# A change to a kernel

A Trainium2 kernel in raw Bass. Each change is traced through the code before it is run; then its result is given, and at the end why.

## The inputs

From the reference program:

~~~python
D_MODEL = 1024
BATCH = 1
SEQ = 256
DEPTH = 2
HEAD_DIM = 64
N_HEADS_A = 4
N_HEADS_B = 4
N_HEADS_C = 4
N_HEADS_D = 4
N_KV_D = 2
DIFF_DIM = HEAD_DIM // 2
IDX_HEADS = 8
IDX_DIM = 64
TOPK_MAX = 256
WINDOW = 128
BLOCK = 128
D_FF = 4 * D_MODEL
D_PLE = 256
ROPE_THETA = 10000.0
EPS = 1e-6
NEG_INF = -1e30
MIX_WIDTH = (N_HEADS_A + N_HEADS_B + N_HEADS_C + N_HEADS_D) * HEAD_DIM
SPLIT_WIDTHS = (
    N_HEADS_A * HEAD_DIM, N_HEADS_A * HEAD_DIM, N_HEADS_A * HEAD_DIM,
    IDX_HEADS * IDX_DIM, IDX_DIM, IDX_HEADS,
    N_HEADS_B * HEAD_DIM, N_HEADS_B * HEAD_DIM, N_HEADS_B * HEAD_DIM,
    N_HEADS_B,
    N_HEADS_C * HEAD_DIM, N_HEADS_C * HEAD_DIM, N_HEADS_C * HEAD_DIM,
    N_HEADS_D * HEAD_DIM, N_KV_D * HEAD_DIM, N_KV_D * HEAD_DIM,
)
D_IN = sum(SPLIT_WIDTHS)
ATTN_GROUPS = ((128, 1), (512, 4), (2048, 16))
N_GROUPS = len(ATTN_GROUPS)
HEADS_PER_GROUP = 6
N_ATTN_HEADS = N_GROUPS * HEADS_PER_GROUP
ATTN_WIDTH = N_ATTN_HEADS * HEAD_DIM
def setup_inputs(seed=0):
    out = dict(first_inputs(seed))
    for name, value in second_inputs(seed + 1).items():
        if name != "x":
            out[name + "_2"] = value
    return out
def setup_inputs(seed=0):
    import zlib
    import numpy as np
    out = dict(_drawn_inputs(seed))
    spreads = {}
    factors = {'lambda_q2': 5.467,
     'diff_subln': 2.851,
     'norm_pre_mlp': 2.765,
     'norm_post_mlp': 2.983,
     'rel_bias_2': 8.0,
     'b_in_2': 8.0,
     'sinks': 4.735}
    for name, (base, spread) in spreads.items():
        noise = np.random.default_rng([zlib.crc32(name.encode()), seed]).standard_normal(out[name].shape)
        drawn = base * np.exp(spread * noise) if base else spread * noise
        out[name] = __import__('jax').numpy.asarray(drawn.astype(out[name].dtype))
    for name, factor in factors.items():
        out[name] = (out[name] * factor).astype(out[name].dtype)
    return out
~~~

## The kernel

This version passes the check below. Parts that the changes do not touch are left out, as marked.

~~~python
import math
from contextlib import ExitStack
import numpy as np
import concourse.bass as bass
from concourse import mybir
F32 = mybir.dt.float32
F32R = mybir.dt.float32r
BF16 = mybir.dt.bfloat16
I32 = mybir.dt.int32
ALU = mybir.AluOpType
ACT = mybir.ActivationFunctionType
AX = mybir.AxisListType
P = 128
DM = 1024
S = 256
TILES = S // P
DEPTH = 2
KB = DM // P
COLS = 512
UK = 4
UNIT = UK * COLS
RAW = 4
PARTS = 2
HD = 64
EPS = 1e-6
LN_EPS = 1e-5
NEG = -1e30
TAKEN = -3e38
TOPK = 64
ALPHA = (2 * DEPTH) ** 0.25
A_Q, A_K, A_V, A_IQ, A_IK, A_IW = 0, 256, 512, 768, 1280, 1344
B_Q, B_K, B_V, B_F = 1352, 1608, 1864, 2120
C_Q, C_K, C_V = 2124, 2380, 2636
D_Q, D_K, D_V = 2892, 3148, 3276
D_IN = 3404
CH1 = 7
LAST1 = D_IN - 6 * COLS
D_FF = 4096
D_PLE = 256
IDX_HEADS = 8
MIX0 = A_IQ
ATTN_W = 1152
HG = 6
GROUPS = ((128, 1), (512, 4), (2048, 16))
# ... lines 45 to 48 left out
RH, RDV = 4, 512
YA_W = 384
D_FF2 = 2816
FJ = D_FF2 // 256
# ... lines 53 to 58 left out
Q_TURN_C, Q_TURN_D = 1, 5
JOBS2 = [("E", m, pair) for pair in range(HG // 2) for m in range(TILES)]
ATT_UNITS = 8
MIXCOL = {"A": 0, "B": 256, "C": 512, "D": 768}
SCALE = {"A": HD ** -0.5, "B": HD ** -0.5, "C": (HD // 2) ** -0.5, "D": HD ** -0.5, "E": HD ** -0.5}
def job_banks(jobs, q):
    if jobs is JOBS2:
        return sum(2 * (m + 1) for _, m, _ in jobs[:q])
    between = 2 * (q >= Q_TURN_C) + 2 * (q >= Q_TURN_D)
    return sum(m + 1 for _, m, _ in jobs[:q]) + between
def job_end(jobs, q):
    return job_banks(jobs, q) + (2 if jobs is JOBS2 else 1) * (jobs[q][1] + 1)
def split_no(blk, t):
    if blk == 0:
        return t if t <= T_QK else t - (T_MIX - T_QK)
    if t <= T2_QK:
        return t
    return t - (T2_YA - T2_QK) - (0 if t <= T2_RET else T2_YB - T2_RET)
class Tally:
    def __init__(self, sem, per, credit=0, step=1):
        self.sem, self.per, self.credit, self.step = sem, per, credit, step
    def at(self, blk, layer, k):
        base = self.credit + (DEPTH * self.per[0] if blk else 0)
        return layer * (self.per[blk] * self.step) + (k + base) * self.step
def constants():
# ... lines 84 to 86 left out
    tri = (np.arange(S)[:, None] <= np.arange(S)[None, :]).astype(np.float32)
# ... lines 88 to 111 left out
    ok = np.concatenate([np.tile((dist >= 0) & (d <= w) & (d % s == 0), (HG, 1)) for w, s in GROUPS])
# ... lines 113 to 117 left out
def program(nc, a, out):
    bias_rows = nc.dram_tensor("bias_rows", (18, P, 512), F32, kind="Internal").ap()
    with ExitStack() as ctx:
        def sb(name, shape, dt=F32):
            return ctx.enter_context(nc.sbuf_tensor(name, shape, dt))
        def psum(name, shape):
            return ctx.enter_context(nc.psum_tensor(name, shape, F32))
        def sem(name):
            return ctx.enter_context(nc.semaphore(name))
# ... lines 127 to 129 left out
        X = sb("X", [P, TILES, DM])
        XH = sb("XH", [P, KB, S], F32R)
        XL = sb("XL", [P, KB, S], F32R)
        MH = sb("MH", [P, UK, S], F32R)
        ML = sb("ML", [P, UK, S], F32R)
        YH = sb("YH", [P, KB, S], F32R)
        YL = sb("YL", [P, KB, S], F32R)
        gains = sb("gains", [P, 2, DM])
        arena = sb("arena", [P, 17100])
        def room(lo, *dims):
            n = int(np.prod(dims))
            ap = arena[:, lo:lo + n]
            if len(dims) == 1:
                return ap
            names = "abcd"[:len(dims)]
            kw = {names[i]: dims[i] for i in range(1, len(dims))}
            return ap.rearrange(f"p ({' '.join(names)}) -> p {' '.join(names)}", **kw)
        Z = room(0, TILES, D_IN)
        DUP = room(6808, TILES, 384)
        QT = room(7576, 21, S)
        PR = room(12952, 2, 4, S)
        PT = room(15000, 2, TILES, 512)
        RL = room(12952, IDX_HEADS, S)
        RT, RTP = (gains[:].rearrange("p a b -> p (a b)")[:, lo:hi] for lo, hi in ((0, 1152), (1152, 1664)))
        CO = gains[:].rearrange("p a b -> p (a b)")[:, 512:1024].rearrange("p (m h d) -> p m h d", m=TILES, d=HD)
        CB = gains[:].rearrange("p a b -> p (a b)")[:, 1664:1920]
        CS = room(7576, TILES, 4, HD)
        NG = room(10240, TILES, DM)
        H = room(0, TILES, COLS)
        TMP = room(2048, TILES, COLS)
        PP = room(4096, TILES, DM)
        SG = room(8192, TILES, COLS)
        PB = room(14400, TILES, D_PLE)
        ZQK = room(0, TILES, 2 * ATTN_W)
        ZV = room(4608, TILES, ATTN_W)
# ... lines 165 to 167 left out
        YA = room(16128, TILES, YA_W)
        BR = YH, YL
        QK = room(0, TILES, 2048)
        VR = room(4096, TILES, 2048)
        QTR = room(8192, 16, S)
        SCT = room(12288, RH, 384)
        RTR = gains[:].rearrange("p a b -> p (a b)")[:, 0:1024].rearrange("p (a m h d) -> p a m h d", a=2, m=TILES, h=2)
        GZ = room(8192, TILES, COLS)
        SZ = room(9216, TILES, COLS)
        M = room(10240, TILES, DM)
# ... lines 178 to 180 left out
        BIN = swap[:]
        tri = swap[:, 0].rearrange("p (m s) -> p m s", m=TILES)
        causal = swap[:, 1].rearrange("p (m s) -> p m s", m=TILES)
        ident = sb("ident", [P, P])
        identb = sb("identb", [P, P], BF16)
        maskb = sb("maskb", [P, 2, P], BF16)
        amask = sb("amask", [P, TILES, S], BF16)
        decay = sb("decay", [P, RH, 2, P])
        rowsb = decay[0:18].rearrange("p a b c -> p (a b c)")[:, 0:512]
        rowsb_of = lambda g: decay[HG * g:HG * g + HG].rearrange("p a b c -> p (a b c)")[:, 0:512]
# ... lines 191 to 206 left out
        IW = sb("IW", [P, TILES, IDX_HEADS])
        SCO = sb("SCO", [P, S])
        m8 = sb("m8", [P, 8])
        LF = sb("LF", [P, 5, TILES, 4])
        bns = sb("bns", [P, 4, 6])
        bna = sb("bna", [P, 4, 2])
        G = psum("G", [P, 4, 512])
        T = psum("T", [P, 2, 512])
        A = psum("A", [P, 2, 512])
# ... lines 216 to 268 left out
        s_const3 = sem("s_const3")
# ... lines 270 to 275 left out
        s_bvec = sem("s_bvec")
        s_brow = sem("s_brow")
# ... lines 278 to 285 left out
        def _(sp):
            def unit(blk, L, u, src, kb, cols, slot):
                sp.wait_ge(s_lo.sem, s_lo.at(blk, L, u - RAW + 1))
                dst = raw[:, slot, 0:kb * cols].rearrange("p (k n) -> p k n", n=cols)
                return sp.dma_start(dst, src).then_inc(s_raw[slot].sem, 16)
            def rows(w, L, r0, kb, c0, cols):
                return w[bass.ds(L, 1), r0:r0 + kb * P, :][:, :, bass.ds(c0, cols)].rearrange(
                    "l (k p) n -> p (l k) n", p=P)
            def const(dst, src, sem_=s_const):
                sp.dma_start(dst, src).then_inc(sem_, 16)
# ... lines 296 to 345 left out
                def bias_in(c, c0, cols, slot):
                    sp.wait_ge(s_evac.sem, s_evac.at(1, L, c - 1))
                    src = a["b_in_2"][bass.ds(L, 1), :][:, bass.ds(c0, cols)].partition_broadcast(P)
                    sp.dma_start(BIN[:, slot:slot + 1, 0:cols], src).then_inc(s_bin[slot].sem, 16)
                def w_in_chunks(i, u0, c0, col0, chunks=2):
                    for c in range(chunks):
                        for k in range(2):
                            u = 2 * c + k
                            unit(1, L, 4 * i + u0 + u, rows(w, L, 512 * k, UK, i * 1024 + (col0 + c * COLS), COLS),
                                 UK, COLS, (u0 + u) % RAW)
                        bias_in(2 * i + c0 + c, i * 1024 + (col0 + c * COLS), COLS, (c0 + c) % 2)
# ... lines 357 to 380 left out
                def gate_up(j, u, k, slot):
                    sp.wait_ge(s_lo.sem, s_lo.at(1, L, u - RAW + 1))
                    dst = raw[:, slot].rearrange("p (k g n) -> p k g n", k=UK, g=2)
                    for g, wt in enumerate((gate, up)):
                        src = wt[bass.ds(L, 1), 512 * k:512 * k + 512, :][:, :, bass.ds(j * 256, 256)].rearrange(
                            "l (k p) n -> p (l k) n", p=P)
                        sp.dma_start(dst[:, :, g, :], src).then_inc(s_raw[slot].sem, 16)
# ... lines 388 to 406 left out
        def landed(blk, L, i, c):
            o, slot = i + c // RAW, c % RAW
            k = o + 1
            if blk and c >= V_FFN:
                if slot < 2:
                    k = o + 2
                elif c >= UNITS2 - 2:
                    k = o + FJ
                else:
                    k = o * 2 - (2 * (V_FFN // RAW) - 17)
            return s_raw[slot].at(blk, L, k)
        def size(blk, c):
            if blk == 0:
                return UK * LAST1 if c in (12, 13) else 2 * COLS if c in (U_PLE0, U_PLE1) else UNIT
            if c in (12, 13):
                return UK * LAST2
            if c in (V_AP, V_AP + 1):
                return 3 * COLS
            small_unit = c >= UNITS2 - 2 or (c >= V_FFN + 4 and c % RAW < 2)
            return 2 * COLS if small_unit else UNIT
        def logit_set(q, x):
            m = JOBS2[q][1]
            n = (m + 1) * P
            g = G[:, 2 * x:2 * x + 2, :].rearrange("p b s -> p (b s)")
            return g[:, 0:3 * n].rearrange("p (g s) -> p g s", g=3)
        def heads_out(q):
            return T[:, (T2_JOB + job_end(JOBS2, q)) % 2, 0:P]
        def logit(q, u):
            return G[:, 2 * (q % 2) + u % 2, u // 2 * S:(u // 2 + 1) * S]
        def rope(eng, engine, scratch, col, heads, d, tab):
            h = d // 2
            x = Z[:, :, col:col + heads * d].rearrange("p m (h d) -> p m h d", d=d)
            u = scratch[:, 0:TILES * heads * d].rearrange("p (m h d) -> p m h d", m=TILES, d=d)
            sin = lambda a_, b_: sind[:, :, tab + a_:tab + b_].unsqueeze(2).to_broadcast([P, TILES, heads, b_ - a_])
            cos = cosd[:, :, tab:tab + d].unsqueeze(2).to_broadcast([P, TILES, heads, d])
            engine.tensor_tensor(u[:, :, :, 0:h], x[:, :, :, h:d], sin(0, h), ALU.mult)
            engine.tensor_tensor(u[:, :, :, h:d], x[:, :, :, 0:h], sin(h, d), ALU.mult)
            eng.drain()
            engine.tensor_tensor(x, x, cos, ALU.mult)
            eng.drain()
            return engine.tensor_tensor(x, x, u, ALU.add)
        def pair(n):
            return A[:, :, :] if n == 2 else G[:, 2 * n:2 * n + 2, :]
        @block.tensor
        def _(pe):
            def unit(blk, L, i, c, hx, lx, k0, kb, cols, dst, first, last, halves=False):
                hi = whi[:, c % PARTS, 0:kb * cols].rearrange("p (k n) -> p k n", n=cols)
                lo = wlo[:, c % PARTS, 0:kb * cols].rearrange("p (k n) -> p k n", n=cols)
# ... lines 455 to 463 left out
                for k, m in order:
                    mm = nc.tensor.matmul(dst(m), hx[:, k0 + k, m * P:(m + 1) * P], lo[:, k, :],
                                          start=False, stop=last and k == kb - 1)
                    if halves and (k, m) == (kb - 1, 0):
                        mm.then_inc(s_half.sem, 1)
                mm.then_inc(s_used.sem, 1)
            def bank_pair(n, cols=COLS):
                return lambda m: pair(n)[:, m, 0:cols]
            def chunk(blk, L, i, c, group, cols=COLS, hx=XH, lx=XL):
                for k in range(2):
                    unit(blk, L, i, c + k, hx, lx, UK * k, UK, cols, bank_pair(group, cols), k == 0, k == 1)
            def transposes(blk, L, i, t, blocks):
                pe.wait_ge(s_tfree.sem, s_tfree.at(blk, L, 2 * i + t - 1))
                for n, src in enumerate(blocks):
                    tr = nc.tensor.transpose(T[:, t % 2, n * P:(n + 1) * P], src, ident[:])
                tr.then_inc(s_t.sem, 1)
            def both(src, blocks):
                return [src[:, m, b * P:(b + 1) * P] for b in blocks for m in range(TILES)]
            def first_chunk(blk, L, c, t, xh, x, group=0):
                for k, (ready, n) in enumerate(((s_xh, xh), (s_x, x))):
                    pe.wait_ge(ready.sem, ready.at(blk, L, n))
                    turn(blk, L, 0, t + 2 * k, X[:, :, k * COLS:(k + 1) * COLS], UK)
                for k in range(2):
                    pe.wait_ge(s_tfree.sem, s_tfree.at(blk, L, t + 2 + 2 * k))
                    unit(blk, L, 0, c + k, XH, XL, UK * k, UK, COLS, bank_pair(group), k == 0, k == 1)
            def second_chunk(blk, L, c, between, group=0):
                unit(blk, L, 0, c, XH, XL, 0, UK, COLS, bank_pair(group), True, False)
                between()
                unit(blk, L, 0, c + 1, XH, XL, UK, UK, COLS, bank_pair(group), False, True)
            def turn(blk, L, i, t, src, nblocks, per=2):
                for b in range(0, nblocks, per):
                    transposes(blk, L, i, t + b // per, both(src, range(b, min(b + per, nblocks))))
            def job_outputs(blk, L, q, jobs, t0):
                kind, m, x = jobs[q]
                pe.wait_ge(s_tfree.sem, s_tfree.at(blk, L, t0 + job_end(jobs, q)))
                if jobs is JOBS1 and q == 0:
                    pe.wait_ge(s_evac.sem, s_evac.at(0, L, CH1))
                pe.wait_ge(s_o.sem, s_o.at(blk, L, q - 1))
                if kind == "E":
                    for h in range(2):
                        for g in range(3):
                            for kt in range(m + 1):
                                mm = nc.tensor.matmul(heads_out(q)[:, h * HD:(h + 1) * HD],
                                                      PT2[m][:, h, kt, g * P:(g + 1) * P],
                                                      ZV[:, kt, (g * HG + 2 * x + h) * HD:][:, 0:HD],
                                                      start=g == 0 and kt == 0, stop=g == 2 and kt == m)
                    mm.then_inc(s_pv.sem, 1)
                    return
                for u in range(4):
                    for kt in range(m + 1):
                        col = {"A": A_V + u * HD, "B": B_V + u * HD, "D": D_V + u // 2 * HD,
                               "C": C_V + (2 * (u // 2) + x) * HD}[kind]
                        mm = nc.tensor.matmul(A[:, q % 2, u * HD:(u + 1) * HD], PT[:, q % 2, kt, u * P:(u + 1) * P],
                                              Z[:, kt, col:col + HD], start=kt == 0, stop=kt == m)
                mm.then_inc(s_pv.sem, 1)
            def job_turn(blk, L, q, jobs, t0, probs):
                kind, m, _ = jobs[q]
                pe.wait_ge(s_exp.sem, s_exp.at(blk, L, q + 1))
                for kt in range(m + 1):
                    t = t0 + job_banks(jobs, q) + kt
                    transposes(blk, L, 0, t, [probs[:, q % 2, u, kt * P:(kt + 1) * P] for u in range(4)])
            def pair_turn(L, q, kt):
                m = JOBS2[q][1]
                pe.wait_ge(s_exp.sem, s_exp.at(1, L, q + 1))
                pe.wait_ge(s_o.sem, s_o.at(1, L, q))
                for h in range(2):
                    t = T2_JOB + job_banks(JOBS2, q) + 2 * kt + h
                    transposes(1, L, 0, t, [PR2[m][:, h, g, kt * P:(kt + 1) * P] for g in range(3)])
            pe.wait_ge(s_bconst, 48)
            nc.tensor.matmul(T[0:18, 0, :], arena[0:32, 256:274], arena[0:32, 512:1024], start=True, stop=True).then_inc(s_bmm, 1)
            pe.sem_inc(s_used.sem, s_used.credit)
            pe.wait_ge(s_xin, 64)
            pe.wait_ge(s_bvec, 1)
            def logits1(L, q):
                kind, m, x = JOBS1[q]
                n = (m + 1) * P
                rows = slice(m * P, (m + 1) * P)
                if kind == "A":
                    pe.wait_ge(s_am.sem, s_am.at(0, L, m + 1))
                if kind in "CD":
                    q0 = Q_TURN_C if kind == "C" else Q_TURN_D
                    pe.wait_ge(s_tfree.sem, s_tfree.at(0, L, T_JOB + job_banks(JOBS1, q0)))
                if kind == "B":
                    pe.wait_ge(s_const3, 48)
                    pe.wait_ge(s_lf.sem, s_lf.at(0, L, 3))
                pe.wait_ge(s_exp.sem, s_exp.at(0, L, q - 1))
                for u in range(4):
                    dst = logit(q, u)
                    if kind == "C":
                        qb, kb = 13 + u // 2, 15 + u // 2
                        part = slice(32 * (2 * x + u % 2), 32 * (2 * x + u % 2) + 32)
                    else:
                        qb, kb = {"A": (5 + u // 2, 7 + u // 2), "B": (9 + u // 2, 11 + u // 2),
                                  "D": (17 + u // 2, 19 + u // 2)}[kind]
                        part = slice(HD * (u % 2), HD * (u % 2) + HD)
                    nc.tensor.matmul(dst[:, 0:n], QT[part, qb, rows], QT[part, kb, 0:n], start=True, stop=False)
                    if kind == "A":
                        mm = nc.tensor.matmul(dst[:, 0:n], identb[:], amask[:, m, 0:n], start=False, stop=True)
                        continue
                    if kind == "B":
                        for kt in range(m + 1):
                            nc.tensor.matmul(dst[:, kt * P:n], LF[:, 4, kt, u:u + 1].to_broadcast([P, P]),
                                             tri[:, kt, kt * P:n], start=False, stop=False)
                    if kind == "D" and m == 1:
                        nc.tensor.matmul(dst[:, 0:P], identb[:], maskb[:, 1], start=False, stop=False)
                    mm = nc.tensor.matmul(dst[:, m * P:n], identb[:], maskb[:, 0], start=False, stop=True)
                mm.then_inc(s_log.sem, 1)
            def logits2(L, q):
                _, m, j = JOBS2[q]
                n = (m + 1) * P
                pe.wait_ge(s_nm.sem, s_nm.at(1, L, q))
                for g in range(3):
                    for h in range(2):
                        part = slice(HD * h, HD * (h + 1))
                        b = 3 * g + j
                        mm = nc.tensor.matmul(logit_set(q, h)[:, g, :], QT2[part, b, m * P:(m + 1) * P],
                                              QT2[part, 9 + b, 0:n], start=True, stop=True)
                mm.then_inc(s_log.sem, 1)
            def run_jobs(blk, L, jobs, t0, logits, probs, beside=None):
                for q in range(len(jobs) + 2):
                    if beside:
                        beside(q, False)
                    if q < len(jobs):
                        logits(L, q)
                    if beside:
                        beside(q, True)
                    if 1 <= q <= len(jobs):
                        job_turn(blk, L, q - 1, jobs, t0, probs)
                    if q >= 2:
                        job_outputs(blk, L, q - 2, jobs, t0)
            with pe.Fori(0, DEPTH) as L:
                first_chunk(0, L, 0, 0, 0, 0)
                for c in range(1, 4):
# ... lines 597 to 600 left out
                def turn_qk(t, *blocks):
                    for b in range(0, len(blocks), 2):
                        transposes(0, L, 0, T_QK + t + b // 2, sum(blocks[b:b + 2], []))
                def dots(m, heads, n_dot):
                    n = (m + 1) * P
                    for h in heads:
                        part = slice(HD * (h % 2), HD * (h % 2) + HD)
                        j = (h - heads[0]) // 2
                        mm = nc.tensor.matmul(A[:, h % 2, j * n:(j + 1) * n], QT[part, h // 2, m * P:n],
                                              QT[part, 4, 0:n], start=True, stop=True)
                    mm.then_inc(s_dot.sem, 1)
                def w_in_unit(c, k, cols=COLS):
                    bank = 2 if c == CH1 - 1 else c % 2
                    unit(0, L, 0, 2 * c + k, XH, XL, UK * k, UK, cols, bank_pair(bank, cols), k == 0, k == 1)
# ... lines 615 to 663 left out
                def inner_turn(i, j):
                    pe.wait_ge(s_h.sem, s_h.at(0, L, i + j + 1))
                    turn(0, L, i, T_MLP + 2 * j, H, UK)
                def down(i, c, first, last, t):
                    pe.wait_ge(s_tfree.sem, s_tfree.at(0, L, 2 * i + t))
                    for n in range(2):
                        unit(0, L, i, c + n, MH, ML, 0, UK, COLS, bank_pair(1 + n), first, last, last and n == 1)
# ... lines 671 to 689 left out
            with pe.Fori(0, DEPTH) as L:
                def w_in_chunk(i, c, u):
                    pe.wait_ge(s_evac.sem, s_evac.at(1, L, 2 * i + c - 1))
                    chunk(1, L, i, u, c % 2)
# ... lines 694 to 701 left out
                def ya_turn(L):
                    pe.wait_ge(s_o.sem, s_o.at(1, L, len(JOBS2)))
                    turn(1, L, 0, T2_YA, YA, 3, per=1)
                def ret_unit(u):
                    if u == 0:
                        pe.wait_ge(s_tfree.sem, s_tfree.at(1, L, T2_JOB))
                    elif u % 2 == 0:
                        pe.wait_ge(s_evac.sem, s_evac.at(1, L, SEG1 + u // 2))
                    unit(1, L, 0, V_RET + u, XH, XL, UK * (u % 2), UK, COLS, bank_pair(2), u % 2 == 0, u % 2 == 1)
# ... lines 711 to 722 left out
                def scores(h):
                    for kt in range(TILES):
                        for b in range(2):
                            o = A[:, h % 2, 0:S] if kt == 0 else A[:, h % 2, S:S + P]
                            mm = nc.tensor.matmul(o, QTR[:, 8 + 2 * h + b, kt * P:(kt + 1) * P],
                                                  QTR[:, 2 * h + b, kt * P:S], start=b == 0, stop=b == 1)
                    mm.then_inc(s_sc.sem, 1)
                def outputs(h):
                    v = lambda kt: VR[:, kt, h * RDV:(h + 1) * RDV]
                    nc.tensor.matmul(A[:, 0], SCT[:, h, 0:P], v(0), start=True, stop=True)
                    nc.tensor.matmul(A[:, 1], SCT[:, h, P:S], v(0), start=True, stop=False)
                    nc.tensor.matmul(A[:, 1], SCT[:, h, S:S + P], v(1), start=False, stop=True).then_inc(s_ro.sem, 1)
                second_chunk(1, L, V_RET + 8, lambda: ya_turn(L), 1)
                pe.wait_ge(s_tfree.sem, s_tfree.at(1, L, T2_RET))
# ... lines 737 to 786 left out
                def inner_turn2(i, j):
                    pe.wait_ge(s_h.sem, s_h.at(1, L, i + j + 1))
                    turn(1, L, i, T2_FFN + 2 * j, H2, 2, per=1)
                def down2(i, c, first, last, t):
                    pe.wait_ge(s_tfree.sem, s_tfree.at(1, L, 2 * i + t))
                    for n in range(2):
                        unit(1, L, i, c + n, MH, ML, 0, 2, COLS, bank_pair(1 + n), first, last, last and n == 1)
# ... lines 794 to 797 left out
                with pe.Fori(0, FJ - 2) as i:
                    chunk(1, L, i, V_FFN + 6, 0)
                    down2(i, V_FFN + 8, False, False, T2_FFN + 4)
                    inner_turn2(i, 2)
                down2(0, V_FFN + 42, False, True, T2_FFN + 2 * FJ)
        @block.scalar
        def _(act):
            def act_(out_, in_, func, **kw):
                return nc.scalar.activation(out_, in_, func, **kw)
            def hi(blk, L, i, c):
                n, slot = size(blk, c), c % RAW
                act.wait_ge(s_raw[slot].sem, landed(blk, L, i, c))
                act.wait_ge(s_used.sem, s_used.at(blk, L, 4 * i + c - 1))
                act_(whi[:, c % PARTS, 0:n], raw[:, slot, 0:n], ACT.Copy).then_inc(s_hi.sem, 1)
            def his(blk, L, i, *cs):
                for c in cs:
                    hi(blk, L, i, c)
            def turn_hi(blk, L, i, t, n, dst, per=2, gain=None):
                for b in range(0, n, per):
                    tt = t + b // per
                    act.wait_ge(s_t.sem, s_t.at(blk, L, 2 * i + tt + 1))
                    k = min(per, n - b)
                    src = T[:, tt % 2, 0:k * S].rearrange("p (k s) -> p k s", s=S)
                    if gain is None:
                        ins = act_(dst[:, b:b + k, :], src, ACT.Copy)
                    else:
                        for kk in range(k):
                            ins = act_(dst[:, b + kk, :], src[:, kk, :], ACT.Copy, scale=gain[:, b + kk:b + kk + 1])
                    ins.then_inc(s_thi.sem, 1)
            def turn_copy(blk, L, t, n, dst):
                for b in range(0, n, 2):
                    tt = t + b // 2
                    act.wait_ge(s_t.sem, s_t.at(blk, L, tt + 1))
                    k = min(2, n - b)
                    act_(dst[:, b:b + k, :], T[:, tt % 2, 0:k * S].rearrange("p (k s) -> p k s", s=S),
                         ACT.Copy).then_inc(s_tfree.sem, 1)
            def root(blk, L, k, norm, n):
                act.wait_ge(s_ms.sem, s_ms.at(blk, L, k))
                act_(stat[:, 1, norm, 0:n], stat[:, 0, norm, 0:n], ACT.Sqrt).then_inc(s_sd.sem, 1)
            def exps(blk, L, q, jobs, probs):
                kind, m, _ = jobs[q]
                n = (m + 1) * P
                act.wait_ge(s_nm.sem, s_nm.at(blk, L, q + 1))
                if kind == "D":
                    act_(es[:, q, :], ds_[:, q, :], ACT.Exp)
                for u in range(4):
                    ins = act_(probs[:, q % 2, u, 0:n], logit(q, u)[:, 0:n], ACT.Exp, bias=nm[:, q, u:u + 1],
                               scale=SCALE[kind], accum_out=ls[:, q, u:u + 1])
                ins.then_inc(s_exp.sem, 1)
            def pair_exps(L, q):
                m = JOBS2[q][1]
                act.wait_ge(s_nm.sem, s_nm.at(1, L, q + 1))
                for h in range(2):
                    ins = act_(PR2[m][:, h], PR2[m][:, h], ACT.Exp, bias=nm[:, q, h:h + 1], scale=SCALE["E"],
                               accum_out=ls[:, q, h:h + 1])
                ins.then_inc(s_exp.sem, 1)
            def pair_copies(L, q):
                m = JOBS2[q][1]
                for kt in range(m + 1):
                    for h in range(2):
                        t = T2_JOB + job_banks(JOBS2, q) + 2 * kt + h
                        act.wait_ge(s_t.sem, s_t.at(1, L, t + 1))
                        act_(PT2[m][:, h, kt], T[:, t % 2, 0:384], ACT.Copy).then_inc(s_tfree.sem, 1)
            def const(dst, src, sem_=s_const2):
                act.dma_start(dst, src).then_inc(sem_, 16)
            with nc.allow_non_contiguous_dma(reason="small parameters"):
                const(arena[0:32, 256:274], a["rel_bias_2"], s_bconst)
                const(arena[0:32, 512:1024], a["c_onehot"], s_bconst)
                const(arena[0:18, 1024:2048].rearrange("p (a b) -> p a b", a=2), a["c_ok"], s_bconst)
                const(room(0, 2, P), a["c_masks"])
                const(bforget, a["b_forget"].rearrange("l n -> (l n)").partition_broadcast(P))
                const(sink, a["sinks"].rearrange("l n -> (l n)").partition_broadcast(P))
                const(subln, a["diff_subln"].rearrange("l n -> (l n)").partition_broadcast(P))
            act.sem_inc(s_exp.sem, s_exp.credit)
            act.wait_ge(s_tab, 1)
            act_(lsum, lsum, ACT.Exp).then_inc(s_le, 1)
            act.wait_ge(s_ang, 1)
            act_(cosd[:], sind[:], ACT.Sin, scale=0.5)
            act.drain()
            act_(sind[:], sind[:], ACT.Sin).then_inc(s_sin, 1)
            act.wait_ge(s_xin, 64)
            act.wait_ge(s_bvec, 1)
            for g in range(3):
                act.dma_start(bias_rows[g::3], rowsb_of(g).unsqueeze(1).to_broadcast([HG, P, 512])).then_inc(s_brow, 16)
            with act.Fori(0, DEPTH) as L:
                act.wait_ge(s_cur.sem, s_cur.at(0, L, 1))
                turn_hi(0, L, 0, 0, UK, XH, gain=prec[:, 0])
                hi(0, L, 0, 0)
                turn_hi(0, L, 0, 2, UK, XH[:, UK:KB], gain=prec[:, 0, UK:KB])
                hi(0, L, 0, 1)
                act.wait_ge(s_x.sem, s_x.at(0, L, 0))
                for m in range(TILES):
                    ins = act_(room(12288, TILES, DM)[:, m], X[:, m, :], ACT.Square, accum_out=stat[:, 0, 0, m:m + 1])
                ins.then_inc(s_ss.sem, 1)
                root(0, L, 1, 0, 2)
                def project(i, c, cols=COLS):
                    act.wait_ge(s_used.sem, s_used.at(0, L, 4 * i + 2 * c + 2))
                    for m in range(TILES):
                        dst = Z[:, m, c * COLS:c * COLS + cols] if isinstance(i, int) else \
                            Z[:, m, bass.ds(i * 1024 + c * COLS, cols)]
                        src = pair(2 if c == CH1 - 1 else c % 2)[:, m, 0:cols]
                        ins = act_(dst, src, ACT.Copy, scale=stat[:, 2, 0, m:m + 1])
                    ins.then_inc(s_evac.sem, 1)
                act.wait_ge(s_rs.sem, s_rs.at(0, L, 1))
                for c in range(3):
                    his(0, L, 0, 2 * c + 2, 2 * c + 3)
                    project(0, c)
                def relus(n_dot, m, heads):
                    n, nj = (m + 1) * P, len(heads) // 2
                    act.wait_ge(s_dot.sem, s_dot.at(0, L, n_dot))
                    act.wait_ge(s_rlf.sem, s_rlf.at(0, L, m))
                    dst = RL[:, heads[0]:heads[0] + len(heads), 0:n].rearrange("p (j b) s -> p b j s", b=2)
                    act_(dst, A[:, :, 0:nj * n].rearrange("p b (j s) -> p b j s", s=n), ACT.Relu).then_inc(s_rl.sem, 1)
                hi(0, L, 0, 8)
                turn_copy(0, L, T_QK, 5, QT)
                hi(0, L, 0, 9)
                project(0, 3)
# ... lines 915 to 919 left out
                act.wait_ge(s_lf.sem, s_lf.at(0, L, 1))
                act_(LF[:, 1], LF[:, 1], ACT.Exp).then_inc(s_lg.sem, 1)
                turn_copy(0, L, T_QK + 3, 4, QT[:, 5:9])
                hi(0, L, 0, 12)
                act.wait_ge(s_lf.sem, s_lf.at(0, L, 2))
                act_(LF[:, 2], LF[:, 2], ACT.Ln).then_inc(s_lg.sem, 1)
                relus(3, 1, range(4, 8))
                turn_copy(0, L, T_QK + 5, 4, QT[:, 9:13])
                hi(0, L, 0, 13)
                project(0, 5)
                for q in range(len(JOBS1)):
                    exps(0, L, q, JOBS1, PR)
                    if q == Q_TURN_C + 1:
                        turn_copy(0, L, T_JOB + job_banks(JOBS1, Q_TURN_C) - 2, 4, QT[:, 13:17])
                        project(0, 6, LAST1)
                    elif q == Q_TURN_D:
                        turn_copy(0, L, T_JOB + job_banks(JOBS1, Q_TURN_D) - 2, 4, QT[:, 17:21])
                    elif q in (3, 4):
                        hi(0, L, 0, 11 + q)
# ... lines 939 to 942 left out
                def squares(k, c, bank, used):
                    for m in range(TILES):
                        if c == 1 and m == 0:
                            act.wait_ge(s_half.sem, s_half.at(0, L, k // 2))
                        elif c == m:
                            act.wait_ge(s_used.sem, s_used.at(0, L, used))
                        act_(room(8192, 2, TILES, COLS)[:, c, m], pair(bank)[:, m, :], ACT.Square,
                             accum_out=stat[:, 0, k, 2 * c + m:2 * c + m + 1]).then_inc(s_sq.sem, 1)
# ... lines 951 to 962 left out
                def inner(i, j, used, bank=0):
                    act.wait_ge(s_used.sem, s_used.at(0, L, 4 * i + used))
                    for m in range(TILES):
                        ins = act_(H[:, m, :], pair(bank)[:, m, :], ACT.Relu, scale=stat[:, 2, 3, m:m + 1])
                    ins.then_inc(s_act.sem, 1)
# ... lines 968 to 1015 left out
                def gate(c, func, dst, src):
                    act.wait_ge(s_evac.sem, s_evac.at(1, L, c + 1))
                    act_(dst, src, func).then_inc(s_sz.sem, 1)
# ... lines 1019 to 1042 left out
                def inner2(i, j, used, bank=0):
                    act.wait_ge(s_used.sem, s_used.at(1, L, 4 * i + used))
                    act_(H2, pair(bank)[:, :, 0:256], ACT.Silu).then_inc(s_act.sem, 1)
# ... lines 1046 to 1061 left out
        def _(pool):
            tt, ts = nc.gpsimd.tensor_tensor, nc.gpsimd.tensor_scalar
            for dst, src in ((tri, "c_tri"), (causal, "c_causal"), (rot[:], "c_rot")):
                pool.dma_start(dst, a[src]).then_inc(s_const3, 16)
            pool.wait_ge(s_const, 16 * N_CONST)
            for n in range(2):
# ... lines 1068 to 1070 left out
            while half:
                for n in range(2):
                    v = lamv[:, n * 128:n * 128 + 64].rearrange("p (l d) -> p l d", d=32)
                    dst = v[:, :, 0:half] if half > 1 else lsum[:, 2 * n:2 * n + 2].unsqueeze(2)
                    ins = tt(dst, v[:, :, 0:half], v[:, :, half:2 * half], ALU.add)
                if half > 1:
                    pool.drain()
                half //= 2
            ins.then_inc(s_tab, 1)
            part = room(2900, TILES, 96)
            pool.wait_ge(s_le, 1)
            tt(lam, lsum[:, 0:2], lsum[:, 2:4], ALU.subtract)
# ... lines 1083 to 1089 left out
            pool.wait_ge(s_sin, 1)
            tt(part, cosd[:], cosd[:], ALU.mult)
            pool.drain()
            ts(cosd[:], part, -2.0, 1.0, ALU.mult, ALU.add)
            ts(sind[:, :, 0:32], sind[:, :, 0:32], -1.0, None, ALU.mult)
            ts(sind[:, :, 64:80], sind[:, :, 64:80], -1.0, None, ALU.mult).then_inc(s_rot0, 1)
# ... lines 1096 to 1098 left out
                nc.gpsimd.tensor_copy(prec[:], pre[:, :, bass.ds(L, 1), :].rearrange("p n l k -> p (n l) k")).then_inc(
                    s_cur.sem, 1)
                nc.gpsimd.tensor_copy(cur[:, 0:4], bforget[:, bass.ds(L * 4, 4)])
                nc.gpsimd.tensor_copy(cur[:, 4:8], sink[:, bass.ds(L * 4, 4)])
                nc.gpsimd.tensor_copy(cur[:, 12:13], lam[:, bass.ds(L, 1)])
                nc.gpsimd.tensor_copy(cur[:, 16:80], subln[:, bass.ds(L * HD, HD)])
                pool.drain()
                ts(cur[:, 8:12], cur[:, 4:8], 1.0 / SCALE["D"], None, ALU.mult).then_inc(s_cur.sem, 1)
                pool.wait_ge(s_evac.sem, s_evac.at(0, L, 1))
                rope(pool, nc.gpsimd, RTP, A_Q, 4, HD, 0)
                pool.drain()
                rope(pool, nc.gpsimd, RTP, A_K, 4, HD, 0).then_inc(s_prope.sem, 1)
                pool.drain()
                pool.wait_ge(s_evac.sem, s_evac.at(0, L, 5))
                rope(pool, nc.gpsimd, RTP, C_Q, 8, 32, 64)
                pool.drain()
                pool.wait_ge(s_evac.sem, s_evac.at(0, L, 6))
                rope(pool, nc.gpsimd, RTP, C_K, 8, 32, 64).then_inc(s_prope.sem, 1)
                pool.drain()
                pool.wait_ge(s_evac.sem, s_evac.at(0, L, CH1))
                rope(pool, nc.gpsimd, RTP, D_K, 2, HD, 0)
                pool.drain()
                for kv in range(2):
                    for r in range(2):
                        ins = nc.gpsimd.tensor_copy(DUP[:, :, P + (2 * kv + r) * HD:P + (2 * kv + r + 1) * HD],
                                                    Z[:, :, D_K + kv * HD:D_K + (kv + 1) * HD])
                ins.then_inc(s_prope.sem, 1)
            pool.wait_ge(s_brow, 48)
            pool.dma_start(decay[:], a["c_decay"]).then_inc(s_dec, 16)
            with pool.Fori(0, DEPTH) as L:
                def bias_tiles(j, free):
                    pool.wait_ge(*free)
                    pool.sem_inc(s_tile, 1)
                    src = bass.AP(bias_rows.tensor, 6 * j * P * 512 + P - 1, [[511, P], [P * 512, 6], [1, S]])
                    pool.dma_start(BR[j % 2][:, 0:6, :].bitcast(F32), src).then_inc(s_br[j % 2].sem, 16)
                bias_tiles(0, (s_t.sem, s_t.at(1, L, T2_QK)))
                bias_tiles(1, (s_t.sem, s_t.at(1, L, T2_QK)))
                bias_tiles(2, (s_nm.sem, s_nm.at(1, L, 2)))
        @block.vector
        def _(dve):
            tt, ts, stt = nc.vector.tensor_tensor, nc.vector.tensor_scalar, nc.vector.scalar_tensor_tensor
            def lo(blk, L, i, c):
                n, slot = size(blk, c), c % RAW
                dve.wait_ge(s_hi.sem, s_hi.at(blk, L, 4 * i + c + 1))
                tt(wlo[:, c % PARTS, 0:n], raw[:, slot, 0:n], whi[:, c % PARTS, 0:n].bitcast(F32),
                   ALU.subtract).then_inc(s_lo.sem, 1)
            def los(blk, L, i, *cs):
                for c in cs:
                    lo(blk, L, i, c)
            def turn_lo(blk, L, i, t, n, hx, lx, per=2, gain=None):
                for b in range(0, n, per):
                    tt_ = t + b // per
                    dve.wait_ge(s_thi.sem, s_thi.at(blk, L, 2 * i + split_no(blk, tt_) + 1))
                    k = min(per, n - b)
                    src = T[:, tt_ % 2, 0:k * S].rearrange("p (k s) -> p k s", s=S)
# ... lines 1154 to 1159 left out
                    ins.then_inc(s_tfree.sem, 1)
            def mean(norm, n, width, halves=False):
                if halves:
                    tt(stat[:, 0, norm, 0:n], stat[:, 0, norm, 0:n], stat[:, 0, norm, n:2 * n], ALU.add)
                    dve.drain()
                return ts(stat[:, 0, norm, 0:n], stat[:, 0, norm, 0:n], 1.0 / width, EPS, ALU.mult, ALU.add)
            def invert(blk, L, k, norm, n):
                dve.wait_ge(s_sd.sem, s_sd.at(blk, L, k))
                return nc.vector.reciprocal(stat[:, 2, norm, 0:n], stat[:, 1, norm, 0:n])
# ... lines 1169 to 1183 left out
            def pair_prep(L, q):
                _, m, j = JOBS2[q]
                if m == 0:
                    dve.wait_ge(s_br[j % 2].sem, s_br[j % 2].at(1, L, j // 2 + 1))
                dve.wait_ge(s_log.sem, s_log.at(1, L, q + 1))
                dve.sem_inc(s_seen, 1)
                for h in range(2):
                    bias = BR[j % 2][:, 3 * h:3 * h + 3, P * (1 - m):S].bitcast(F32)
                    nc.vector.tensor_tensor_reduce(PR2[m][:, h], logit_set(q, h), bias, 1.0, 2 * NEG, ALU.add, ALU.max,
                                                   mx[:, q, h:h + 1])
                dve.drain()
                ts(nm[:, q, 0:2], mx[:, q, 0:2], -SCALE["E"], None, ALU.mult).then_inc(s_nm.sem, 1)
            def pair_outputs(L, q):
                _, m, j = JOBS2[q]
                dve.wait_ge(s_pv.sem, s_pv.at(1, L, q + 1))
                nc.vector.reciprocal(rl[:, q, 0:2], ls[:, q, 0:2])
                dve.drain()
                tt(YA[:, m, 2 * j * HD:2 * (j + 1) * HD].rearrange("p (h d) -> p h d", h=2),
                   heads_out(q).rearrange("p (h d) -> p h d", h=2),
                   rl[:, q, 0:2].unsqueeze(2).to_broadcast([P, 2, HD]), ALU.mult).then_inc(s_o.sem, 1)
            def copy_turned(blk, L, q, jobs, t0, dst):
                kind, m, _ = jobs[q]
                w = 4 * P
                for kt in range(m + 1):
                    t = t0 + job_banks(jobs, q) + kt
                    dve.wait_ge(s_t.sem, s_t.at(blk, L, t + 1))
                    nc.vector.tensor_copy(dst[:, q % 2, kt, 0:w], T[:, t % 2, 0:w]).then_inc(s_tfree.sem, 1)
            def outputs(blk, L, q, jobs):
                kind, m, x = jobs[q]
# ... lines 1213 to 1232 left out
            def run_jobs(blk, L, jobs, t0, dst, beside=None):
                for q in range(len(jobs) + 2):
                    if q < len(jobs):
                        prep(blk, L, q, jobs)
                    if 1 <= q <= len(jobs):
                        copy_turned(blk, L, q - 1, jobs, t0, dst)
                    if q >= 2:
                        outputs(blk, L, q - 2, jobs)
                    if beside:
                        beside(q)
# ... lines 1243 to 1266 left out
            dve.drain()
            tt(rowsb, rowsb, ok[:, 1], ALU.add).then_inc(s_bvec, 1)
            nc.vector.tensor_copy(maskb[:], room(0, 2, P))
            dve.wait_ge(s_xin, 64)
# ... lines 1271 to 1274 left out
            def times_gain(L, norm, row, c, bank, *tiles):
                cols = slice(c * COLS, (c + 1) * COLS)
                for m in tiles:
                    dve.wait_ge(s_sq.sem, s_sq.at(0, L, 2 * (norm - 2 + c) + m + 1))
                    tt(NG[:, m, cols], pair(bank)[:, m, :], gains[:, row, cols], ALU.mult).then_inc(s_ng.sem, 1)
            def add_normed(norm):
                dve.drain()
                for c, done in enumerate((s_xh, s_x)):
                    for m in range(TILES):
                        xc = X[:, m, c * COLS:(c + 1) * COLS]
                        ins = stt(out=xc, in0=NG[:, m, c * COLS:(c + 1) * COLS], scalar=stat[:, 2, norm, m:m + 1],
                                  in1=xc, op0=ALU.mult, op1=ALU.add)
                    ins.then_inc(done.sem, 1)
            with dve.Fori(0, DEPTH) as L:
# ... lines 1289 to 1296 left out
                dve.wait_ge(s_rot0, 1)
                dve.wait_ge(s_const3, 48)
                rope(dve, nc.vector, RT, A_IQ, 9, HD, 0)
                ts(IW[:], Z[:, :, A_IW:A_IW + IDX_HEADS], IDX_HEADS ** -0.5 * HD ** -0.5, None, ALU.mult)
# ... lines 1301 to 1305 left out
                def scores(m):
                    n = (m + 1) * P
                    sc = SCO[:, 0:n]
                    dve.drain()
                    dve.wait_ge(s_rl.sem, s_rl.at(0, L, 1 + 2 * m))
                    ts(sc, RL[:, 0, 0:n], IW[:, m, 0:1], None, ALU.mult)
                    for h in range(1, IDX_HEADS):
                        dve.drain()
                        ins = stt(out=sc, in0=RL[:, h, 0:n], scalar=IW[:, m, h:h + 1], in1=sc, op0=ALU.mult, op1=ALU.add)
                    ins.then_inc(s_rlf.sem, 1)
                    dve.drain()
                    tt(sc, sc, causal[:, m, 0:n], ALU.add)
                def pick(m, keys):
                    sc = SCO[:, 0:(m + 1) * P]
                    for _ in range(keys // 8):
                        dve.drain()
                        nc.vector.max(m8[:], sc)
                        dve.drain()
                        nc.vector.match_replace(out=sc, in_to_replace=m8[:], in_values=sc, imm_value=TAKEN)
                def mask(m):
                    n = (m + 1) * P
                    sc = SCO[:, 0:n]
                    dve.drain()
                    ts(sc, sc, TAKEN / 2, NEG, ALU.is_gt, ALU.mult)
                    dve.drain()
                    tt(amask[:, m, 0:n], sc, causal[:, m, 0:n], ALU.min).then_inc(s_am.sem, 1)
                def gates(step):
                    if step == 0:
# ... lines 1334 to 1342 left out
                    if step == 1:
                        ts(LF[:, 2], LF[:, 1], 1.0, None, ALU.add).then_inc(s_lf.sem, 1)
                        return
                    tt(LF[:, 3], LF[:, 3], LF[:, 2], ALU.subtract)
                    dve.drain()
                    ts(LF[:, 4], LF[:, 3], -1.0 / SCALE["B"], None, ALU.mult).then_inc(s_lf.sem, 1)
                scores(0)
                pick(0, TOPK // 2)
# ... lines 1351 to 1359 left out
                def beside(q):
                    if q == 0:
                        lo(0, L, 0, 13)
                    elif q == 3:
                        dve.wait_ge(s_evac.sem, s_evac.at(0, L, CH1))
                        rope(dve, nc.vector, RT, D_Q, 4, HD, 0).then_inc(s_rope.sem, 1)
                    if q in (0, 1, 4, 5):
                        pick(1, TOPK // 4)
                    if q == 5:
                        mask(1)
                    elif q in (6, 7):
                        lo(0, L, 0, 8 + q)
# ... lines 1372 to 1395 left out
                dve.wait_ge(s_sq.sem, s_sq.at(0, L, 4))
                mean(2, 2, DM, halves=True).then_inc(s_ms.sem, 1)
                times_gain(L, 2, 0, 1, 0, 1)
                invert(0, L, 3, 2, 2)
# ... lines 1400 to 1406 left out
                def inner(i, j, bank=0):
                    dve.wait_ge(s_act.sem, s_act.at(0, L, i + j + 1))
                    for m in range(TILES):
                        ins = stt(out=H[:, m, :], in0=pair(bank)[:, m, :], scalar=stat[:, 2, 3, m:m + 1], in1=H[:, m, :],
                                  op0=ALU.mult, op1=ALU.mult)
                    ins.then_inc(s_h.sem, 1)
# ... lines 1413 to 1429 left out
                dve.wait_ge(s_sq.sem, s_sq.at(0, L, 8))
                mean(4, 2, DM, halves=True).then_inc(s_ms.sem, 1)
                times_gain(L, 4, 1, 1, 2, 1)
                lo(0, L, 0, U_PLE1)
# ... lines 1434 to 1449 left out
                def project(i, c, dst, cols=COLS):
                    dve.wait_ge(s_used.sem, s_used.at(1, L, 4 * i + 2 * c + 2))
                    dve.wait_ge(s_bin[c % 2].sem, s_bin[c % 2].at(1, L, i + c // 2 + 1))
                    bank = 2 if SEG1 <= c < SEG1 + ATT_UNITS // 2 else c % 2
                    tt(dst, pair(bank)[:, :, 0:cols], BIN[:, c % 2, 0:cols].unsqueeze(1).to_broadcast([P, TILES, cols]),
                       ALU.add).then_inc(s_evac.sem, 1)
# ... lines 1456 to 1499 left out
                def decayed(h):
                    dve.wait_ge(s_sc.sem, s_sc.at(1, L, h + 1))
                    tt(SCT[:, h, 0:S], A[:, h % 2, 0:S], decay[:, h].rearrange("p a b -> p (a b)"), ALU.mult)
                    tt(SCT[:, h, S:S + P], A[:, h % 2, S:S + P], decay[:, h, 0], ALU.mult).then_inc(s_sd2.sem, 1)
# ... lines 1504 to 1548 left out
                def gated(n, used, gate_col, dst):
                    dve.wait_ge(s_used.sem, s_used.at(1, L, used))
                    tt(dst, pair(1 - n), VR[:, :, gate_col + n * COLS:gate_col + (n + 1) * COLS],
                       ALU.mult).then_inc(s_evac.sem, 1)
# ... lines 1553 to 1569 left out
                def residual(c, bank, used, half=None):
                    for m in range(TILES):
                        if half and m == 0:
                            dve.wait_ge(s_half.sem, s_half.at(1, L, half))
                        elif m == (1 if half else 0):
                            dve.wait_ge(s_used.sem, s_used.at(1, L, used))
                        xc = X[:, m, c * COLS:(c + 1) * COLS]
                        ins = stt(out=xc, in0=xc, scalar=ALPHA, in1=pair(bank)[:, m], op0=ALU.mult, op1=ALU.add)
                        dve.drain()
                        nc.vector.bn_stats(bns[:, 2 * m + c, :], xc)
                    return ins
# ... lines 1581 to 1608 left out
                def inner2(i, j, bank=0):
                    dve.wait_ge(s_act.sem, s_act.at(1, L, i + j + 1))
                    tt(H2, H2, pair(bank)[:, :, 256:512], ALU.mult).then_inc(s_h.sem, 1)
# ... lines 1612 to 1628 left out
def kernel(**inputs):
    import concourse.bacc as bacc
    from concourse.bass_utils import run_bass_kernel_spmd
    nc = bacc.Bacc("TRN2", target_bir_lowering=False, num_devices=1)
    arrays = {f"in_{k}": np.ascontiguousarray(v) for k, v in {**inputs, **constants()}.items()}
    a = {k[3:]: nc.dram_tensor(k, v.shape, mybir.dt.from_np(v.dtype), kind="ExternalInput").ap()
         for k, v in arrays.items()}
    out = nc.dram_tensor("out", (1, S, DM), F32, kind="ExternalOutput").ap()
    program(nc, a, out)
    return run_bass_kernel_spmd(nc, [arrays], core_ids=[0]).results[0]["out"]
~~~

## The check

Each version is built for the chip and then run in the instruction-level simulator with its race detector on. The run must end, and the outputs must be finite and agree with the reference within bounds. A version can fail by a data race, a semaphore race, a deadlock, NaN or inf, wrong values, a read of memory that it has not written, or a refusal by the build. The simulator fills memory that was never written with NaN and refuses most reads of bytes that still belong to an earlier tile.

## Change 1, to the kernel above

~~~diff
--- before.py
+++ after.py
@@ -544,11 +544,10 @@
                     q0 = Q_TURN_C if kind == "C" else Q_TURN_D
                     pe.wait_ge(s_tfree.sem, s_tfree.at(0, L, T_JOB + job_banks(JOBS1, q0)))
                 if kind == "B":
-                    pe.wait_ge(s_const3, 48)
+                    pe.wait_ge(s_const3, 64)
                     pe.wait_ge(s_lf.sem, s_lf.at(0, L, 3))
                 pe.wait_ge(s_exp.sem, s_exp.at(0, L, q - 1))
                 for u in range(4):
-                    dst = logit(q, u)
                     if kind == "C":
                         qb, kb = 13 + u // 2, 15 + u // 2
                         part = slice(32 * (2 * x + u % 2), 32 * (2 * x + u % 2) + 32)
@@ -556,17 +555,21 @@
                         qb, kb = {"A": (5 + u // 2, 7 + u // 2), "B": (9 + u // 2, 11 + u // 2),
                                   "D": (17 + u // 2, 19 + u // 2)}[kind]
                         part = slice(HD * (u % 2), HD * (u % 2) + HD)
-                    nc.tensor.matmul(dst[:, 0:n], QT[part, qb, rows], QT[part, kb, 0:n], start=True, stop=False)
+                    nc.tensor.matmul(logit(q, u)[:, 0:n], QT[part, qb, rows], QT[part, kb, 0:n], start=u < 2, stop=False,
+                                     skip_group_check=True)
+                def onto(u, lo_, hi_, lhsT, rhs, last):
+                    return nc.tensor.matmul(logit(q, u)[:, lo_:hi_], lhsT, rhs, start=False, stop=last and u >= 2,
+                                            skip_group_check=True)
+                for u in range(4):
                     if kind == "A":
-                        mm = nc.tensor.matmul(dst[:, 0:n], identb[:], amask[:, m, 0:n], start=False, stop=True)
+                        mm = onto(u, 0, n, identb[:], amask[:, m, 0:n], True)
                         continue
                     if kind == "B":
                         for kt in range(m + 1):
-                            nc.tensor.matmul(dst[:, kt * P:n], LF[:, 4, kt, u:u + 1].to_broadcast([P, P]),
-                                             tri[:, kt, kt * P:n], start=False, stop=False)
+                            onto(u, kt * P, n, LF[:, 4, kt, u:u + 1].to_broadcast([P, P]), tri[:, kt, kt * P:n], False)
                     if kind == "D" and m == 1:
-                        nc.tensor.matmul(dst[:, 0:P], identb[:], maskb[:, 1], start=False, stop=False)
-                    mm = nc.tensor.matmul(dst[:, m * P:n], identb[:], maskb[:, 0], start=False, stop=True)
+                        onto(u, 0, P, identb[:], maskb[:, 1], False)
+                    mm = onto(u, m * P, n, identb[:], maskb[:, 0], True)
                 mm.then_inc(s_log.sem, 1)
             def logits2(L, q):
                 _, m, j = JOBS2[q]
@@ -876,9 +879,6 @@
             act.drain()
             act_(sind[:], sind[:], ACT.Sin).then_inc(s_sin, 1)
             act.wait_ge(s_xin, 64)
-            act.wait_ge(s_bvec, 1)
-            for g in range(3):
-                act.dma_start(bias_rows[g::3], rowsb_of(g).unsqueeze(1).to_broadcast([HG, P, 512])).then_inc(s_brow, 16)
             with act.Fori(0, DEPTH) as L:
                 act.wait_ge(s_cur.sem, s_cur.at(0, L, 1))
                 turn_hi(0, L, 0, 0, UK, XH, gain=prec[:, 0])
@@ -1123,6 +1123,9 @@
                         ins = nc.gpsimd.tensor_copy(DUP[:, :, P + (2 * kv + r) * HD:P + (2 * kv + r + 1) * HD],
                                                     Z[:, :, D_K + kv * HD:D_K + (kv + 1) * HD])
                 ins.then_inc(s_prope.sem, 1)
+            pool.wait_ge(s_bvec, 1)
+            for g in range(3):
+                pool.dma_start(bias_rows[g::3], rowsb_of(g).unsqueeze(1).to_broadcast([HG, P, 512])).then_inc(s_brow, 16)
             pool.wait_ge(s_brow, 48)
             pool.dma_start(decay[:], a["c_decay"]).then_inc(s_dec, 16)
             with pool.Fori(0, DEPTH) as L:
~~~

### Trace

1. The hunks in order.
- `logits1`, kind B: `pe.wait_ge(s_const3, 48)` becomes `64`.
- `logits1`: `dst = logit(q, u)` is dropped. The QK matmuls of all four u run first, with `start=u < 2` and `skip_group_check=True`.
- A helper `onto` issues every mask, forget and amask matmul with `start=False` in a second loop over u, in banks 2*(q%2) and 2*(q%2)+1 of G.
- Scalar preamble: `act.wait_ge(s_bvec, 1)` and three DMAs from `rowsb_of(g)` to `bias_rows` go.
- Pool, after its first `Fori`: the same wait and the same three DMAs, each raising `s_brow` by 16, just ahead of `pool.wait_ge(s_brow, 48)`.

2. The PSUM order in `logits1`. `logit(q, u)` is `G[:, 2 * (q % 2) + u % 2, u // 2 * S:(u // 2 + 1) * S]`. For q=0: u=0 is bank 0 columns 0-255, u=1 is bank 1 columns 0-255, u=2 is bank 0 columns 256-511, u=3 is bank 1 columns 256-511. Does the new order lose a partial sum? The Trainium skill, in its PSUM page, says a first-flagged matmul clears the written-bits of the whole 2 KiB bank over the quadrants it writes, and that one without the flag overwrites where the bit is clear and adds where it is set.
 - u=0 (start) clears bank 0 and sets bits on columns 0:n. u=1 does so in bank 1.
 - u=2 (no start) meets clear bits at 256:256+n in bank 0 and overwrites. u=3 does the same in bank 1.
 - Nothing clears a bank after that, so each `onto` adds to its own columns.
 Leaving `start=True` on u=2 would have erased the bits of u=0 before its mask matmul; `start=u < 2` is what avoids that. The columns are disjoint for n=128 and n=256.

3. Are the ranges in `onto` the old ones? A: 0..n. B: kt*P..n against `tri[:, kt, kt * P:n]`, width n-kt*P. D with m=1: 0..P. The last one: m*P..n, width 128. All stay within columns the QK matmul has written, and widths match. For kind C, u and u+2 have the same `part`, because it depends on `u % 2` and x; so each bank gets QK writes from one row strip. The signal `mm.then_inc(s_log.sem, 1)` sits on the last `onto` of u=3, and PE matmuls finish in program order, so one increment covers both banks. `stop` is set on the last `onto` of u=2 and u=3, one per bank. No remaining line of `logits1` uses `dst`.

4. Reuse of the banks. `pe.wait_ge(s_exp.sem, s_exp.at(0, L, q - 1))` still precedes the first matmul of the job, so the Scalar reads of job q-2 in those two banks are over. The second loop comes after it too. That holds.

5. The removed Scalar wait. Does Scalar now write anything the preamble still uses? `rowsb` is built with `ok[:, 1]`, arena 1024:2048, and `maskb` is copied from `room(0, 2, P)`. Scalar's first writes there are `project(0, 0)` into Z.
 - PE still has `pe.wait_ge(s_bvec, 1)` ahead of its loop, so every `s_t` and `s_used` count that Scalar waits on follows the `rowsb` add.
 - `project` also follows `act.wait_ge(s_rs.sem, s_rs.at(0, L, 1))`. The DVE line raising `s_rs` is left out, but it is loop work queued after the `maskb` copy.
 - The early XH and whi writes and the Square into 12288 upward touch neither range.
 The lost wait is covered.

6. The moved DMAs. The source is `decay[0:18]`, final at `s_bvec` 1, which Pool now waits for itself. The printed overwriter of `decay` is `pool.dma_start(decay[:], a["c_decay"])`, behind `s_brow` 48 = 3×16, the full count. The readers of `bias_rows` are the `bias_tiles` DMAs, issued by Pool after that same wait. One queue does not order a DMA that reads what an earlier DMA writes, but the full semaphore count orders these. A plain SBUF-to-DRAM copy from GpSimd is legal, without cast. Moving them behind the first layer loop only makes `s_dec` later.

7. Now the changed number. Which lines raise `s_const3`? On Pool: `for dst, src in ((tri, "c_tri"), (causal, "c_causal"), (rot[:], "c_rot")): pool.dma_start(dst, a[src]).then_inc(s_const3, 16)`. Three trips: 16, 32, 48. It runs once, outside any loop. The diff adds no increment: the new Pool DMAs raise `s_brow`, and the old ones did too.

8. Could an unseen line supply the missing 16? Both `const` helpers default to other semaphores (`s_const`, `s_const2`) and take `sem_`, and parts of the SP preamble are left out, so a fourth increment is not excluded by text alone. However, the printed DVE line `dve.wait_ge(s_const3, 48)` stands before `rope(dve, ...)` and guards later reads of `causal`, and PE's old wait before reading `tri` was also 48. With four DMAs of 16 in flight together, 48 could be reached before all of them had landed, since engine completions from any of them fill the count; such a wait would be meetable by different increments, and the earlier version passes a race check. The printed total of exactly 48 fits both waits. So 48 is likely the maximum the semaphore reaches.

9. Following it. In layer 0, PE reaches the first job of kind "B" in JOBS1 (the list's line is left out, but `kind == "B"`, `B_Q` and the QT blocks 9-12 show such jobs exist). It runs `pe.wait_ge(s_const3, 64)` with the value at 48. The queue is in order, so no further matmul issues and `s_log` for that job is never raised. DVE's preparation of that job and Scalar's `act.wait_ge(s_nm.sem, s_nm.at(blk, L, q + 1))` then stop. Pool stops in its rope work once `s_evac` for later chunks fails to come, so it never reaches its moved DMAs. No engine can move PE on.

10. Weighing. The reordered accumulation holds by the bits of step 2, and the relocated DMAs hold by `pool.wait_ge(s_bvec, 1)` and the full `s_brow` count. The wait for 64 against a total of 48 is met on every schedule at the first B job of layer 0, before any output is written. The forecast is a hang; the remaining doubt is a fourth increment in a left-out line.

Verdict before the run: it deadlocks (chance of passing: 5 in 100).

### Result

The version deadlocked.

~~~text
DeadlockException: Deadlock detected!
simulate(): machine quiescent with 16 timeline(s) still parked — deadlock:
  The program has branches, so an instruction said to be still to come may never run.
  Core 0: PE is stuck at I-1368 (EventSemaphore, just before kernel.py:558): s_const3 (Sem157) is 48 and must be >= 64. Everything found on this core that adds to it has run; PL I-6717 (DMACopy, kernel.py:1065) is the last in program order.
  Core 0: DVE is stuck at I-7133 (TensorReduce, kernel.py:1177): s_log (Sem129) is 0 and must be >= 1. PE I-1385 (Matmult, kernel.py:561) would add 1, but comes 13 instructions after I-1368, where PE is stuck; 15 more i
~~~

## Trying a fix

Steps 7 to 9 found this. The message has PE at I-1368 with `s_const3` 48 against 64, every adder found having run, and DVE waiting for `s_log` 1. The wait must ask for 48; a fourth increment would have no load behind it.

~~~diff
--- before.py
+++ after.py
@@ -545,5 +545,5 @@
                     pe.wait_ge(s_tfree.sem, s_tfree.at(0, L, T_JOB + job_banks(JOBS1, q0)))
                 if kind == "B":
-                    pe.wait_ge(s_const3, 64)
+                    pe.wait_ge(s_const3, 48)
                     pe.wait_ge(s_lf.sem, s_lf.at(0, L, 3))
                 pe.wait_ge(s_exp.sem, s_exp.at(0, L, q - 1))
~~~

Three loads of 16 make 48, so PE passes the wait with `tri` landed, and `s_log` can rise. The patch adds no increment. What the hang hid now runs: the split accumulation with `start=u < 2`, and the three Pool DMAs raising `s_brow` to 48. Steps 2 to 6 argue for both; the remaining risk is a left-out line that relied on the removed Scalar wait or on earlier bias DMAs. Chance of passing: 91 in 100.

The patched version passed the check.

The run confirms that 48 lets PE go on and that the result passes; the patched version was not run on a chip. The patch cures the fault: PE waits for the full count of the three loads before it reads `tri`. It gives up only the raised number. The reordered matmuls and the moved DMAs stay, but no run tested either alone.

## Why change 1 failed

The deciding rule comes from the code and the message: no wait may exceed the sum of the increments that can come before it. Before the change, `pe.wait_ge(s_const3, 48)` asked for exactly the full count of the three Pool loads, so it protected the read of `tri` and could be met. A chip should hang too: the Trainium skill's page on debugging hangs names unsatisfiable semaphore waits as a cause.

The trace in hindsight. The forecast of the trace was right, and by the real cause. Step 7 decided it by counting 16, 32, 48, and step 9 followed the block to PE, DVE and Scalar.

Step 5 has a false statement: "every `s_t` and `s_used` count that Scalar waits on follows the `rowsb` add". `pe.sem_inc(s_used.sem, s_used.credit)` stands before `pe.wait_ge(s_bvec, 1)`, so the credit does not follow it. The step's result survives, because the preceding `turn_hi` waits on `s_t`. That step's placing of `s_rs` also rests on a left-out line.

Step 6 says that the move "only makes `s_dec` later". That is too narrow: `s_brow` and the filling of `bias_rows` come later too. The order that the step relies on still holds.

Step 10 says that the wait for 64 "is met on every schedule". Read as satisfied, that is false: PE reaches the wait on every schedule, and it is satisfied on none.

Step 8 left open a fourth increment in unprinted code; the message closes that. The patched version keeps the reordered matmuls and the moved DMAs, so the check accepts the two together.

To carry over. When a change raises a semaphore threshold or removes an increment, add up every increment that can precede the wait; if the threshold exceeds that total, the wait can never be met.
